# A change to a kernel

A Trainium2 kernel in raw Bass. Each change is traced through the code before it is run; then its result is given, and at the end why.

## The inputs

From the reference program:

~~~python
D_MODEL = 1024
BATCH = 1
SEQ = 256
DEPTH = 2
N_META = 16
BLOCK = 128
PAD = BLOCK - N_META
ROPE_THETA = 10000.0
NORM_EPS = 1e-6
MASK_VALUE = -1e30
MLA_HEADS = 8
MLA_Q_LORA = 256
MLA_KV_LORA = 128
MLA_NOPE = 64
MLA_ROPE = 32
MLA_V = 64
MLA_QK = MLA_NOPE + MLA_ROPE
SB_HEADS = 8
SB_HEAD_DIM = 64
DIFF_HEADS = 4
DIFF_HEAD_DIM = 64
DIFF_V_DIM = 2 * DIFF_HEAD_DIM
N_BRANCHES = 3
MLA_OUT = MLA_HEADS * MLA_V
SB_OUT = SB_HEADS * SB_HEAD_DIM
DIFF_QK = DIFF_HEADS * 2 * DIFF_HEAD_DIM
DIFF_OUT = DIFF_HEADS * DIFF_V_DIM
BRANCH_WIDTH = MLA_OUT + SB_OUT + DIFF_OUT
D_FF = 4 * D_MODEL
IN_SIZES = (MLA_Q_LORA, MLA_KV_LORA, MLA_ROPE,
            SB_OUT, SB_OUT, SB_OUT,
            DIFF_QK, DIFF_QK, DIFF_OUT,
            N_BRANCHES * D_MODEL)
IN_COLS = sum(IN_SIZES)
MOBA_HEAD_DIM = 128
MOBA_HEADS = D_MODEL // (2 * MOBA_HEAD_DIM)
MOBA_BLOCK = 256
MOBA_TOPK = 3
MOBA_QBLOCK = 32
GLA_DV = 128
GLA_HEADS = D_MODEL // (2 * GLA_DV)
GLA_DK = GLA_DV // 2
def setup_inputs(seed=0):
    out = dict(first_inputs(seed))
    for name, value in second_inputs(seed + 1).items():
        if name != "x":
            out[name + "_2"] = value
    return out
def setup_inputs(seed=0):
    import zlib
    import numpy as np
    out = dict(_drawn_inputs(seed))
    spreads = {}
    factors = {'mla_cq_norm_g': 8.0,
     'mla_ckv_norm_g': 6.136,
     'mla_q_norm_g': 8.0,
     'mla_k_norm_g': 7.693,
     'diff_q_norm_g': 3.447,
     'diff_k_norm_g': 3.57,
     'diff_out_norm_g': 3.11,
     'gate_b': 6.011,
     'rpe_bias_2': 10.772,
     'ev_gk_b_2': 8.0,
     'ev_norm_2': 27.923,
     'od_a_log_2': 3.989,
     'od_norm_2': 34.313}
    for name, (base, spread) in spreads.items():
        noise = np.random.default_rng([zlib.crc32(name.encode()), seed]).standard_normal(out[name].shape)
        drawn = base * np.exp(spread * noise) if base else spread * noise
        out[name] = __import__('jax').numpy.asarray(drawn.astype(out[name].dtype))
    for name, factor in factors.items():
        out[name] = (out[name] * factor).astype(out[name].dtype)
    return out
~~~

## The kernel

This version passes the check below. Parts that the changes do not touch are left out, as marked.

~~~python
import math
from contextlib import contextmanager
import numpy as np
import concourse.bass as bass
from concourse import mybir
F32 = mybir.dt.float32
ALU = mybir.AluOpType
ACT = mybir.ActivationFunctionType
AX = mybir.AxisListType.X
P = 128
D = 1024
DC = D // P
# ... lines 13 to 21 left out
SW = T + META + P + META
# ... lines 23 to 26 left out
NE, TOPK, NG = 64, 6, 8
ROUTED_SCALE = 2.5
# ... lines 29 to 32 left out
GROUP = 32
FOUR, HALVES, MOST = (0, 1, 2, 3), (0, 0, 1, 1), (0, 0, 0, 1)
BODY = (HALVES, FOUR, MOST, MOST, HALVES)
BODIES = 5
UNITS = 1 + len(BODY) * BODIES + 1
MORE_TABLES, SHARED_UP, SHARED_DOWN = 2, 3, 4
NOV = SEQ * TOPK // (GROUP + 1)
NU = UNITS + NOV // 2 + 2
# ... lines 41 to 56 left out
def groups():
    n_first, n_most, n_half = 4, 2 * BODIES, 4 * BODIES
    ranks = {"first": iter(range(n_first)), 3: iter(range(n_first, n_first + n_most)),
# ... lines 60 to 69 left out
def shape_constants():
# ... lines 71 to 74 left out
    am, sm = np.zeros((P, SW)), np.zeros((P, SW))
# ... lines 76 to 119 left out
    base = [1 + GROUP * a for _, _, _, a in groups()] + [1 + 2 * GROUP * j + GROUP * a for j, a in more]
# ... lines 121 to 125 left out
    at, out = 0, {}
# ... lines 127 to 147 left out
def dense_parts():
    def wide(name, index, c0, n, rows=D, step=256, r0=0):
        return [(name, index, r0, rows, c0 + s * step, step) for s in range(n)]
    parts = []
    for L in range(DEPTH):
        sb_qk, sb_v, dq, dk, dv, gate = [wide("w_in", L, c0, n) for c0, n in (
            (416, 4), (1440, 2), (1952, 2), (2464, 2), (2976, 2), (3488, 12))]
# ... lines 155 to 164 left out
    shared = [wide(f"sh_w_{n}_2", L, 0, 1) if n != "down" else wide("sh_w_down_2", L, 0, 1, 256, D)
# ... lines 166 to 182 left out
        self.sem, self.n, self.known = nc.alloc_semaphore(name), 0, known.get(name, {})
        self.at, self.turns, self.loop = {}, {}, None
    def up(self, instruction, *what):
        instruction.then_inc(self.sem, 1)
        self.n += 1
        if what:
            self.at[what] = self.n
        return self.n
    def mark(self, *what):
        self.at[what] = self.n
    def of(self, *what):
        return self.known.get(what, 1)
# ... lines 195 to 217 left out
def build(nc, io, out_ap, known):
    te, ve, ac, po, sp = nc.tensor, nc.vector, nc.scalar, nc.gpsimd, nc.sync
    sb = nc.alloc_sbuf_tensor
    PS = nc.alloc_psum_tensor("PS", [P, 8, 512], F32)
# ... lines 222 to 224 left out
    EIDI = sb("EIDI", [P, 4 * NU], mybir.dt.int32)
# ... lines 226 to 229 left out
    MOD = MODS[:, :].rearrange("p (l c) -> p l c", l=DEPTH)
# ... lines 231 to 263 left out
    def cst(name, parts=P):
        a, w = CONST_AT[name]
        return CST[0:parts, a:a + w]
# ... lines 267 to 275 left out
    def ps(*what):
        return PS[:, bank_of.get(what, 0), :]
    ident, ones = cst("ident"), cst("ones")
    ONE = EPSC[:, 2:3]
    S = SEQ
# ... lines 281 to 294 left out
    DQ, DK, DV = area(A2, 3, 8, 64), area(A2 + 1536, 3, 8, 64), area(A2 + 3072, 3, 4, 128)
# ... lines 296 to 375 left out
    M_SC, M_SE, M_WT = ar.get(2, NE), ar.get(2, 72), ar.get(2, NE)
    M_G8, M_GS, M_GM = ar.get(2, 8, 8), ar.get(2, 12), ar.get(2, 8)
    M_M8, M_RP, M_Y = ar.get(2, 8), ar.get(2, 72), ar.get(2, D)
    M_SEL, M_WC = ar.get(2, NE), ar.get(2, 4, 2)
    M_HT, M_XG, M_XT = ar.get(2, D), ar.get(DC, P), ar.get(D)
    M_EX, M_YE = M_HT[:, 0].rearrange("p (h f s) -> p h f s", h=2, f=2), M_HT[:, 1].rearrange("p (q w) -> p q w", q=2)
    M_PM, M_PWT, M_IW = ar.get(2, 4, GROUP), ar.get(2, P), ar.get(NU, 2)
    M_RKG, M_WTG = ar.get(2, 4 * NU), ar.get(2, 4 * NU)
    M_TURN, M_RKT, M_ONE = ar.get(2 * S), ar.get(S), ar.get(4 * UNITS)
# ... lines 385 to 389 left out
    M_PM1, M_WC1 = ar.get(2, 4, GROUP), ar.get(2, 4, 2)
    tokens = [nc.dram_tensor(f"tokens{L}", (SEQ, D), F32, kind="Internal").ap() for L in range(DEPTH)]
# ... lines 392 to 401 left out
    B_GU, B_X, B_D = 4, 5, (6, 7)
    def summed(c):
        return PS[:, c // 2, c % 2 * S:(c % 2 + 1) * S]
    def weights(L, e):
# ... lines 406 to 424 left out
        before = done.n
# ... lines 426 to 432 left out
    def tensor_program():
        PE, VE, AC = PES[0], VES[0], ACS[0]
# ... lines 435 to 438 left out
        def mm(out, lhsT, rhs, start=True, stop=True):
            return te.matmul(out, lhsT, rhs, start=start, stop=stop, skip_group_check=True)
# ... lines 441 to 443 left out
        def bank(what, *readers):
            while turn[0] % 8 in held:
                turn[0] += 1
            b = turn[0] % 8
            turn[0] += 1
            for done, label in owed[b]:
                te.wait_ge(done.sem, done.of(*label))
            owed[b] = [(done, what) for done in readers]
            assert what not in bank_of, what
            bank_of[what] = b
            return PS[:, b, :]
# ... lines 455 to 468 left out
        def feature_steps(what, src, kc, width, n_slots, readers, fresh=None):
            for s in range(n_slots):
                n, slot = uses[0], take(kc, 256)
                for j in range(2):
                    label = what + (2 * s + j,)
                    o = bank(label, readers(2 * s + j))
                    for k in range(kc):
                        if fresh and s == 0 and j == 0:
                            te.wait_ge(VE.sem, VE.of(*fresh, k))
# ... lines 478 to 540 left out
        def first_layer(L):
# ... lines 542 to 571 left out
            gate = feature_steps(("gate", L), H[:, :, lo:T], DC, T - lo, 12, lambda j: AC if j < 2 else reader(j))
# ... lines 573 to 621 left out
            beside = in_turn((sb_v, 3), (gate, 1), (sb_v, 3), (gate, 3))
# ... lines 623 to 639 left out
            beside = beside_sb(tokens("dq"), tokens("dk"), tokens("dv"), no_products(), no_products(), gate,
# ... lines 641 to 790 left out
        def even_mixer():
# ... lines 792 to 800 left out
            for h in range(4):
                o = bank(("even rb", h), reader(h))
                PE.up(mm(o, E_RPB[0:32, h, :], cst("bucket_rev", 32)), "even rb", h)
# ... lines 804 to 859 left out
            def moba():
# ... lines 861 to 864 left out
                def turn(h):
                    te.wait_ge(VE.sem, VE.of("moba probs", h))
                    o = bank(("moba turned", h), VE)
                    for c in range(3):
                        m = transposed(o[:, c * P:(c + 1) * P], E_PB[h % 2][:, c * P:(c + 1) * P])
                    PE.up(m, "moba turned", h)
# ... lines 871 to 889 left out
                for h in range(4):
                    te.wait_ge(VE.sem, VE.of("moba turned", h))
# ... lines 892 to 917 left out
        def odd_mixer():
# ... lines 919 to 945 left out
            def prepare(u):
# ... lines 947 to 949 left out
                r, cum = HALF[u], cst("cum")
# ... lines 951 to 953 left out
                for p in range(2):
                    for j, (w, x) in enumerate(((cum, O_GD), (cst("chunk_ones"), O_GD), (ident, O_BETA))):
# ... lines 956 to 958 left out
                for q in range(2):
                    o = bank(("gb", u, q), AC)
                    for h in range(4):
                        j = 4 * q + h
                        m = mm(o[:, h * P:(h + 1) * P], O_GD[:, u, j:j + 1].broadcast_to([P, P]), cum)
                    PE.up(m, "gb", u, q)
                one = lambda x, e, p: x[r, e // 4, head(e, p):head(e, p) + 1].broadcast_to([CH, CH])
# ... lines 966 to 974 left out
                by_tokens("k turned", u, O_K)
                yield
                te.wait_ge(VE.sem, VE.of("am", u, 0))
                by_chunk(("am turned", u), lambda e, p: AM[HALF[p], e, :], lambda e, p: ident[HALF[p], HALF[p]], VE)
# ... lines 979 to 1003 left out
            def v_turned(u):
                te.wait_ge(VE.sem, VE.of("silu", 5))
                by_tokens("v turned", u, O_V)
                yield
            def chunks():
                for n, (t, u) in enumerate(CHUNKS):
                    GB, KBG, VB, KEND, KCT, VN, QK, BB, TI, TT, AM, XX = odd_tiles(u)
                    heads = [(h, p) for h in range(4) for p in range(2)]
                    te.wait_ge(VE.sem, VE.of("v turned", u, 1))
# ... lines 1013 to 1056 left out
        def moe_layer(L):
            o = [bank(("router", L, t), AC) for t in range(2)]
            while turn[0] % 8 > 2:
                turn[0] += 1
            product = bank(("shared gate", L), VE)
            held.append(bank_of["shared gate", L])
            gate = take(DC, 256)
            def shared_part(slot, out, f, k0, k1):
# ... lines 1065 to 1077 stand in the diff
                    for done, label in owed[b]:
                        te.wait_ge(done.sem, done.of(*label))
                    owed[b] = []
            for t in range(2):
                for q in range(2):
                    what = ("ht", L, t, q)
                    o = bank(what, AC)
                    for c in range(4):
                        m = transposed(o[:, c * P:(c + 1) * P], H[:, 4 * q + c, t * P:(t + 1) * P])
                    PE.up(m, *what)
            def by_group(o, at, lhs, rhs):
                for t in range(2):
                    m = mm(o[:, at + t * rhs.shape[1]:at + (t + 1) * rhs.shape[1]], lhs[0:NE, t * P:(t + 1) * P], rhs)
                return m
            def numbers(*label, pm=M_PM, wc=M_WC, at=0):
                for t in range(2):
# ... lines 1094 to 1101 stand in the diff
            for t in range(2):
                mm(o[0:NE, 0:1], M_SEL[:, t, :], ones[:, 0:1], start=t == 0, stop=t == 1)
            for t in range(2):
                m = mm(o[0:NE, NE:2 * NE], ones[:, 0:NE], M_SEL[:, t, :], start=t == 0, stop=t == 1)
            PE.up(m, "counts", L)
            o = bank(("turned", L), AC)
            for t in range(2):
                m = transposed(o[0:NE, t * P:(t + 1) * P], M_SEL[:, t, :])
            PE.up(m, "turned", L)
            o = bank(("ranks", L), VE)
# ... lines 1112 to 1123 stand in the diff
                    for t in range(2):
                        m = mm(o[:, c * P:(c + 1) * P], M_HT[:, t, (4 * half + c) * P:(4 * half + c + 1) * P],
                               M_PM[:, t].rearrange("p g s -> p (g s)"), start=t == 0, stop=t == 1)
                PE.up(m, "first x", L, half)
            held.extend(B_D)
            te.wait_ge(AC.sem, AC.of("ht", L, 1, 1))
            te.wait_ge(VE.sem, VE.of("picked 0", L))
            first_x(0)
            te.wait_ge(VE.sem, VE.of("weights", L))
            o = bank(("weights turned", L), AC)
# ... lines 1134 to 1150 stand in the diff
                    m = transposed(PS[:, B_X, c * P:(c + 1) * P], M_XT[:, (4 * half + c) * P:(4 * half + c + 1) * P])
                PE.up(m, *what)
            def spread(kind):
                if kind == HALVES:
                    return [(0, 2 * GROUP, 0), (2 * GROUP, 2 * GROUP, 1)]
                return [(GROUP * g, GROUP, x) for g, x in enumerate(kind)]
            def gate_up(kind, slots, what, fresh=False):
# ... lines 1158 to 1163 stand in the diff
                            m = mm(PS[at:at + n, B_GU, g * 256:(g + 1) * 256], M_XG[:, k, at:at + n], w[x][:, k, :],
                                   start=k == 0, stop=k == DC - 1)
                    PE.up(m, *what, g)
                    if fresh and g == 0:
                        rest_of_gate()
            def down(kind, slots, what):
                w = [slots(2, x).rearrange("p (k w) -> p k w", k=2) for x in sorted(set(kind))]
                for q in range(2):
                    for f in range(2):
                        for at, n, x in spread(kind):
                            m = mm(PS[at:at + n, B_D[q], :], M_HB[:, f, at:at + n], w[x][:, f, 512 * q:512 * q + 512],
# ... lines 1175 to 1180 left out
            def turn_hidden(what):
                for f in range(2):
                    m = transposed(PS[:, B_D[0], f * P:(f + 1) * P], M_HM[:, f * P:(f + 1) * P])
                PE.up(m, *what)
            def slots(u, extra=0):
                def slot(which, x):
                    n = LOADS.index((which, u if which < 2 else u - 1, x))
# ... lines 1188 to 1190 left out
            def more_tables():
                te.wait_ge(VE.sem, VE.of("more groups", L))
                o, n = PS[:, B_X, :], M_MORE.shape[1]
                by_group(o, 0, M_RKO, M_MORE[0:NE])
                by_group(o, 2 * n, M_TURN[:, S:2 * S], M_MORE[0:NE])
                PE.up(mm(o[:, 4 * n:5 * n], index, M_MORE[0:NE]), "more groups", L)
            def shared_up():
                te.wait_ge(shared_up_landed, 16 * (L + 1))
                slot = SHU.rearrange("p (k w) -> p k w", k=DC)
                shared_part(slot, PS[:, B_X, :], 0, 0, DC)
                PE.up(shared_part(slot, PS[:, B_X, :], 1, 0, DC), "shared up", L)
            def shared_down():
# ... lines 1203 to 1206 left out
                PE.up(m, "shared down", L)
            def unit(what, kind, last, slots, landings, at, u):
# ... lines 1209 to 1212 left out
                if u == 0:
                    held.clear()
                    settle(*range(8))
# ... lines 1216 to 1219 left out
                if last:
                    te.wait_ge(AC.sem, at(AC, what + ("turned before",)))
                    te.wait_ge(VE.sem, at(VE, what + ("numbers before",)))
# ... lines 1223 to 1227 left out
                if u == SHARED_UP:
                    te.wait_ge(VE.sem, VE.of("shared hidden", L))
# ... lines 1230 to 1236 left out
                te.wait_ge(VE.sem, at(VE, what + ("chosen",)))
# ... lines 1238 to 1241 left out
                numbers(*what, "numbers")
# ... lines 1243 to 1246 left out
            def excess():
                te.wait_ge(VE.sem, VE.of("excess", L))
                mm(PS[0:NE, B_D[1], 4:5], before[0:NE, 0:NE], M_COL[0:NE, 4:5])
                PE.up(mm(PS[:, B_D[1], 5:6], ones[0:NE, :], M_COL[0:NE, 4:5]), "excess", L)
            free = uses[0] - 4
            settle(B_GU)
            static = lambda done, label: done.of(*label)
            for u in range(UNITS - 1):
# ... lines 1255 to 1257 left out
            with repeat(te, PE, turns, "more", L) as i:
                unit(("more", L), HALVES, HALVES, slots(UNITS - 1, 16 * i), 16 * UNITS + 16 * i,
                     lambda done, label: done.of(*label) + done.turns_of("more", L) * i, UNITS - 1)
            te.wait_ge(VE.sem, VE.of("before more", L) + VE.turns_of("more", L) * turns)
            te.wait_ge(AC.sem, AC.of("before more", L) + AC.turns_of("more", L) * turns)
            def last_slot(which, x):
                n = LOADS.index((which, UNITS - 1, x))
# ... lines 1265 to 1267 left out
        def moe_end(L, turns, last_down):
            te.wait_ge(VE.sem, VE.of("last weights", L))
            last_down()
            te.wait_ge(tokens_landed[L], 16 * UNITS + 16 * turns)
# ... lines 1272 to 1286 left out
        for L in range(DEPTH):
# ... lines 1288 to 1291 left out
        PE, VE, AC = PES[1], VES[1], ACS[1]
# ... lines 1293 to 1295 left out
        PE, VE, AC = PES[2], VES[2], ACS[2]
        moe_end(1, turns, last_down)
    def vector_program():
        PE, VE, AC = PES[0], VES[0], ACS[0]
        def own():
            ve.wait_ge(VE.sem, VE.so_far())
        def copy(what, dst, src):
            ve.wait_ge(PE.sem, PE.of(*what))
            VE.up(ve.tensor_copy(dst, src), *what)
# ... lines 1305 to 1308 left out
        def even_steps(what, n, dst):
            for c in range(n):
                if c % 2 == 0:
                    copy(what + (c,), *dst(c, ps(*what, c)))
                yield
        def even_tokens(what, n_slots, tiles, dst, quarter=None, leave=()):
            for s in range(n_slots):
                for t, (t0, n) in enumerate(tiles):
# ... lines 1317 to 1323 left out
                    elif t % 2 == 0:
                        copy(what + (s, t), *dst(s, t, ps(*what, s, t)[0:n, 0:256]))
                    yield
        def norm_rope(what, TMt, gain, d, nope, cos, sin, work, L):
# ... lines 1328 to 1335 left out
            VE.up(ve.tensor_tensor(fl, fl, sc1.unsqueeze(2).broadcast_to([P, 24, d]), ALU.mult))
            own()
            VE.up(ve.tensor_tensor(fl, fl, gain.unsqueeze(1).broadcast_to([P, 24, d]), ALU.mult))
            x1, x2 = TMt[:, :, :, nope:nope + hf], TMt[:, :, :, nope + hf:d]
            cb = cos.rearrange("p (t d) -> p t d", t=3).unsqueeze(2).broadcast_to([P, 3, 8, hf])
            sbn = sin.rearrange("p (t d) -> p t d", t=3).unsqueeze(2).broadcast_to([P, 3, 8, hf])
# ... lines 1342 to 1350 left out
            VE.up(ve.tensor_tensor(x1, t4[0], t4[1], ALU.subtract))
# ... lines 1352 to 1356 left out
        def softmax(what, scale, dst, s):
            ve.wait_ge(PE.sem, PE.of(*what))
            n, segments = wide(what[1]), asked(what[1])
            VE.up(ve.scalar_tensor_tensor(dst[:, 0:n], ps(*what)[:, 0:n], scale, cst("causal_add")[:, 0:n], ALU.mult, ALU.add), *what)
# ... lines 1361 to 1365 left out
            VE.up(ve.reciprocal(ST[:, s + 6:s + 6 + len(segments)], ST[:, s + 3:s + 3 + len(segments)]))
        def turned(what, par):
            ve.wait_ge(PE.sem, PE.of(*what, "turned"))
# ... lines 1369 to 1383 left out
        def first_layer(L):
# ... lines 1385 to 1388 left out
            copy(("cq", L, 0), CQ[:, 0, :], ps("cq", L, 0)[:, 0:T])
            copy(("cq", L, 2), CQ[:, 2, :], ps("cq", L, 2)[:, 0:T])
# ... lines 1391 to 1409 left out
            VE.up(ve.tensor_tensor(LAM[:, 4:5], LAM[:, 3:4], LAM[:, 2:3], ALU.subtract))
# ... lines 1411 to 1419 left out
            for t, (t0, n) in enumerate(TILES[1:], 1):
                copy(("uq", L, t, 0), QTM[0:n, t, 0:4, :], ps("uq", L, t, 0)[0:n, 0:384].rearrange("p (h d) -> p h d", h=4))
# ... lines 1422 to 1432 left out
            VE.up(ve.tensor_copy(KTM[:, :, :, 64:96], KR.unsqueeze(2).broadcast_to([P, 3, 8, 32])), "k whole", L)
# ... lines 1434 to 1436 left out
                        ve.wait_ge(PE.sem, PE.of("gate", L, c))
                        VE.up(ve.tensor_scalar(gates(c)[:, 0, lo:T], ps("gate", L, c)[:, 0:T - lo], col("gate_b", 24 * L + c), None, ALU.add),
                              "gate", L, c)
                    yield
            gate = gate_steps()
            run(norm_rope("q", QTM, row("mla_q_norm_g", 96 * L, 96 * L + 96), 96, 64, cst("mla_cos"), cst("mla_sin"), WORK, L))
# ... lines 1443 to 1448 left out
            beside = in_turn((sb_v, 3), (gate, 1), (sb_v, 3), (gate, 3))
# ... lines 1450 to 1466 left out
            beside = beside_sb(
# ... lines 1468 to 1560 left out
            ve.wait_ge(AC.sem, AC.of("c by rows", L, 1))
# ... lines 1562 to 1593 left out
        def norms_with_modulations():
            edges = (("mix", 0, 0, 3), ("ffn", 0, 1, 0), ("mix", 1, 1, 3))
            own()
            for e, (n, l, L, which) in enumerate(edges):
                g, b = cols(f"ln_{n}_g_2", 8 * l, DC), cols(f"ln_{n}_b_2", 8 * l, DC)
                by = MOD[:, L, 8 * which + 8:8 * which + 16]
# ... lines 1600 to 1632 left out
        def even_mixer():
# ... lines 1634 to 1687 left out
            def gla():
# ... lines 1689 to 1711 left out
                for h in range(4):
                    ve.wait_ge(PE.sem, PE.of("gla a", h))
                    VE.up(ve.tensor_tensor(E_ATM[:, h], ps("gla a", h)[:, 0:2 * CH].rearrange("p (t c) -> p t c", t=2),
                                           cst("gla_causalT").unsqueeze(1).broadcast_to([P, 2, CH]), ALU.mult), "gla a", h)
                    if h % 2:
                        yield
                for h in range(4):
                    og = E_OG[:, h, :].rearrange("p (t r c) -> p t r c", t=2, r=2)
                    copy(("gla o", h, 0), og[:, :, 0, :], ps("gla o", h, 0)[:, 0:2 * CH].rearrange("p (t c) -> p t c", t=2))
# ... lines 1721 to 1726 left out
                for n in range(4):
# ... lines 1728 to 1733 left out
                    VE.up(ve.tensor_tensor(E_STA, E_STA, E_DL[:, :, n:n + 1].broadcast_to([P, 2, P]), ALU.mult))
# ... lines 1735 to 1756 left out
        def odd_mixer():
# ... lines 1758 to 1767 left out
            def every(name, a=0):
                at = CONST_AT[name][0] + a
                return CST[:, at:at + CH].unsqueeze(1).broadcast_to(short)
            def decay_inputs():
                copy(("ba",), O_BA.rearrange("p a b -> p (a b)"), ps("ba")[:, 0:32])
                own()
                VE.up(ve.tensor_tensor(O_GD, O_BA[:, :, 8:16], row("od_dt_bias_2", 0, 8).unsqueeze(1).broadcast_to([P, 2, 8]), ALU.add), "dt")
# ... lines 1775 to 1780 left out
                VE.up(ve.tensor_tensor(O_GD, O_GD, O_EA.unsqueeze(1).broadcast_to([P, 2, 8]), ALU.mult))
# ... lines 1782 to 1809 left out
            def prepare(u):
                GB, KBG, VB, KEND, KCT, VN, QK, BB, TI, TT, AM, XX = odd_tiles(u)
                GC, EK, BE, BG = [O_SMALL[:, u, 8 * j:8 * j + 8] for j in range(4)]
                copy(("gc", u), O_SMALL[:, u, 0:24], ps("gc", u)[:, 0:24])
                own()
                VE.up(ve.tensor_tensor(EK, EK, GC, ALU.subtract), "ek", u)
                yield
                each = GC.unsqueeze(2).broadcast_to(short)
# ... lines 1818 to 1820 left out
                VE.up(ve.tensor_tensor(XX, XX, each, ALU.subtract), "dt log", u)
# ... lines 1822 to 1836 left out
                for t in range(2):
                    es = slice(4 * t, 4 * t + 4)
                    kp = heads(ps("k turned", u, t))
                    ve.wait_ge(PE.sem, PE.of("k turned", u, t))
                    VE.up(ve.tensor_tensor(KBG[:, es, :], kp, BG[:, es].unsqueeze(2).broadcast_to([P, 4, P]), ALU.mult))
                    VE.up(ve.tensor_tensor(KEND[:, es, :], kp, EK[:, es].unsqueeze(2).broadcast_to([P, 4, P]), ALU.mult), "k turned", u, t)
                yield
                VE.up(ve.tensor_tensor(TT, every("chunk_ident"), AM, ALU.subtract), "tt", u, 0)
                ve.wait_ge(PE.sem, PE.of("am turned", u))
                own()
                VE.up(ve.tensor_tensor(AM, BB, every("levelT", CH), ALU.mult), "am", u, 1)
                VE.up(ve.tensor_tensor(TI, every("chunk_ident"), eight(ps("am turned", u)), ALU.subtract), "am turned", u)
# ... lines 1849 to 1854 left out
                for s in range(1, 6):
# ... lines 1856 to 1859 left out
                    if s < 5:
                        ve.wait_ge(PE.sem, PE.of("tt", u, s))
                        VE.up(ve.tensor_tensor(TI, TI, eight(ps("ti", u, s)), ALU.subtract), "ti", u, s)
                    ve.wait_ge(PE.sem, PE.of("tt", u, s))
                    VE.up(ve.tensor_tensor(TT, TT, eight(ps("tt", u, s)), ALU.subtract), "tt", u, s)
                    yield
                copy(("kct", u, 0), KCT[:, 0:4, :], heads(ps("kct", u, 0)))
                yield
            def v_turned(u):
                VB, BE = odd_tiles(u)[2], O_SMALL[:, u, 16:24]
                for t in range(2):
                    es = slice(4 * t, 4 * t + 4)
                    ve.wait_ge(PE.sem, PE.of("v turned", u, t))
                    VE.up(ve.tensor_tensor(VB[:, es, :], heads(ps("v turned", u, t)), BE[:, es].unsqueeze(2).broadcast_to([P, 4, P]),
                                           ALU.mult), "v turned", u, t)
# ... lines 1875 to 1882 left out
            def chunks():
                decayed = odd_tiles(0)[1]
                for n, (t, u) in enumerate(CHUNKS):
# ... lines 1886 to 1896 left out
                    if n < 2:
# ... lines 1898 to 1900 left out
                        VE.up(ve.tensor_tensor(decayed.rearrange("q (p h) c -> q p h c", p=2), O_STATE.rearrange("q (p h) c -> q p h c", p=2),
                                               last.broadcast_to([P, 2, 4, P]), ALU.mult))
# ... lines 1903 to 1926 left out
        def moe_layer(L):
            rb = row("moe_router_b_2", NE * L, NE * L + NE)
            VE.up(ve.tensor_scalar(M_NUM, cst("iota"), -float(OUTSIDE), None, ALU.add))
            for t in range(2):
                VE.up(ve.tensor_copy(M_WC[:, t, :, 0], cst("token")[:, t:t + 1].broadcast_to([P, 4])))
                VE.up(ve.tensor_copy(M_WC1[:, t, :, 0], cst("token")[:, t:t + 1].broadcast_to([P, 4])))
# ... lines 1933 to 1937 left out
            VE.up(ve.tensor_tensor(M_SE[:, :, 0:NE], M_SC, rb.unsqueeze(1).broadcast_to([P, 2, NE]), ALU.add))
# ... lines 1939 to 1953 left out
            VE.up(ve.tensor_tensor(se, se, M_GM.unsqueeze(3).broadcast_to([P, 2, NG, 8]), ALU.subtract))
# ... lines 1955 to 1962 left out
            VE.up(ve.tensor_tensor(M_WT, M_SEL, M_SC, ALU.mult))
            sm = M_M8[:, :, 0:1]
            own()
            VE.up(ve.tensor_reduce(sm, M_WT, AX, ALU.add))
# ... lines 1967 to 1970 left out
            VE.up(ve.scalar_tensor_tensor(KEYC, o[:, 0:1], float(NE), cst("key_col", NE), ALU.mult, ALU.add))
            VE.up(ve.scalar_tensor_tensor(M_KEY[0:NE], o[:, NE:2 * NE], float(NE), cst("key_row", NE), ALU.mult, ALU.add))
# ... lines 1973 to 1978 left out
            VE.up(ve.tensor_scalar(M_ONE[0:NE], cst("rank_of", NE), RANK, None, ALU.is_equal))
            ve.wait_ge(PE.sem, PE.of("ranks", L))
            ve.wait_ge(AC.sem, AC.of("turned", L))
            VE.up(ve.scalar_tensor_tensor(M_RKT[0:NE], ps("ranks", L)[0:NE, 0:S], 1.0, M_TURN[0:NE, 0:S], ALU.add, ALU.mult), "ranks", L)
            VE.mark("sorted", L)
            def pick(p, pm, *label):
                VE.up(ve.tensor_tensor(pm, cst("iota")[:, 0:GROUP].unsqueeze(1).unsqueeze(1).broadcast_to([P, 2, 4, GROUP]),
                                       M_RKG[:, :, bass.ds(p * 4, 4)].unsqueeze(3).broadcast_to([P, 2, 4, GROUP]), ALU.is_equal), *label)
            def weigh(p, wc, *label):
                VE.up(ve.tensor_copy(wc[:, :, :, 1], M_WTG[:, :, bass.ds(p * 4, 4)]), *label)
            def numbers_kept(p, *label, at=0):
                VE.up(ve.tensor_copy(M_IW[:, bass.ds(p, 1), :], PS[:, B_D[1], at:at + 2]), *label)
            def numbers(p, column, made, *label, at=0):
                o = PS[:, B_D[1], at:at + 2]
                ve.tensor_scalar(M_IX[:, column:column + 1], o[:, 0:1], float(OUTSIDE), None, ALU.add).then_inc(made, 1)
                numbers_kept(p, *label, at=at)
            o = ps("by group", L)
            n = 4 * UNITS
            ve.wait_ge(PE.sem, PE.of("ranks by group", L))
            VE.up(ve.tensor_tensor(M_RKG[:, :, 0:n], o[:, 0:2 * n].rearrange("p (t g) -> p t g", t=2),
# ... lines 1999 to 2015 stand in the diff
            ve.wait_ge(PE.sem, PE.of("numbers 0", L))
            numbers(1, 1, first_numbered[L], "numbers 1", L, at=2)
            numbers_kept(0, "numbers 0", L)
            n_first, n_most, n_half = 4, 2 * BODIES, 4 * BODIES
            VE.up(ve.tensor_scalar(A, RANK, float(n_first + n_most + n_half), float(GROUP), ALU.is_lt, ALU.mult))
            VE.up(ve.tensor_scalar(B, RANK, float(n_first + n_most), float(GROUP), ALU.is_lt, ALU.mult))
# ... lines 2022 to 2025 left out
            VE.up(ve.tensor_tensor(OFF, A, PAST, ALU.subtract))
            own()
            VE.up(ve.tensor_tensor(PAST, CNT, OFF, ALU.subtract))
            own()
            VE.up(ve.tensor_scalar(M_ABOVE[0:NE], cst("above", NE), PAST, None, ALU.is_lt))
# ... lines 2031 to 2033 left out
            gp = ps("shared gate", L).rearrange("p (f s) -> p f s", f=2)
            up = PS[:, B_X, :].rearrange("p (f s) -> p f s", f=2)
            ve.wait_ge(AC.sem, AC.of("shared sigmoid", L))
            VE.up(ve.tensor_tensor(ex, ex, gp, ALU.mult), "shared gate", L)
            n_more = 4 * (NU - UNITS)
            def excess_tables():
                o = PS[:, B_D[1], :]
                ve.wait_ge(PE.sem, PE.of("excess", L))
                VE.up(ve.tensor_copy(FROM, o[0:NE, 4:5]))
                VE.up(ve.tensor_scalar(M_EVEN, cst("more_entry")[:, 0:n_more:4], o[:, 5:6], None, ALU.is_lt))
# ... lines 2044 to 2047 left out
                VE.up(ve.tensor_scalar(M_MORE[0:NE], cst("more_entry", NE), FROM, None, ALU.is_ge))
                own()
                VE.up(ve.tensor_scalar(M_BELOW[0:NE], cst("more_entry", NE), TO, None, ALU.is_ge))
# ... lines 2051 to 2053 left out
                VE.up(ve.tensor_tensor(M_MORE[0:NE], M_MORE[0:NE], M_BELOW[0:NE], ALU.subtract))
                VE.up(ve.tensor_scalar(M_RKO[0:NE], M_RKT[0:NE], OFF, None, ALU.subtract), "more groups", L)
                VE.up(ve.tensor_copy(NTI[:, L:L + 1], M_NT[:, 1:2]), "turns", L)
            def more_tables():
                o = PS[:, B_X, :]
                ve.wait_ge(PE.sem, PE.of("more groups", L))
                VE.up(ve.tensor_tensor(M_RKG[:, :, 4 * UNITS:4 * NU], o[:, 0:2 * n_more].rearrange("p (t g) -> p t g", t=2),
                                       cst("base")[:, 4 * UNITS:4 * NU].unsqueeze(1).broadcast_to([P, 2, n_more]), ALU.subtract))
                VE.up(ve.tensor_copy(M_WTG[:, :, 4 * UNITS:4 * NU], o[:, 2 * n_more:4 * n_more].rearrange("p (t g) -> p t g", t=2)))
                VE.up(ve.tensor_copy(EIDI[:, 4 * UNITS:4 * NU], o[:, 4 * n_more:5 * n_more]), "entries", L)
            def shared_hidden():
                ve.wait_ge(PE.sem, PE.of("shared up", L))
                VE.up(ve.tensor_tensor(hb, ex, up, ALU.mult), "shared hidden", L)
# ... lines 2067 to 2069 left out
            def pair(what, p, before, at, u):
                VE.at[what + ("numbers before",)] = VE.n
# ... lines 2072 to 2074 left out
                pick(p + 2, M_PM)
                weigh(p + 2, M_WC, *what, "chosen")
# ... lines 2077 to 2084 left out
                if before:
                    for q in range(2):
                        ve.wait_ge(PE.sem, at(PE, what + ("d", q)))
                        VE.up(ve.tensor_copy(M_YE[:, q, :], PS[:, B_D[q], :]), *what, "ye", q)
                ve.wait_ge(PE.sem, at(PE, what + ("numbers",)))
                numbers(p + 2, 0, numbered[L], *what, "numbers")
# ... lines 2091 to 2094 left out
            for u in range(UNITS - 1):
# ... lines 2096 to 2098 left out
            with repeat(ve, VE, turns, "more", L) as i:
                pair(("more", L), i + (UNITS - 1), True, lambda done, label: done.of(*label) + done.turns_of("more", L) * i, UNITS - 1)
            ve.wait_ge(PE.sem, PE.of("before more", L) + PE.turns_of("more", L) * turns)
            ve.wait_ge(AC.sem, AC.of("before more", L) + AC.turns_of("more", L) * turns)
            return lambda: weights_turned(turns + (UNITS - 2))
        def moe_end(L, last_weights):
            last_weights()
            VE.mark("last weights", L)
            ve.wait_ge(PE.sem, PE.of("last down", L, 0))
            VE.up(ve.tensor_copy(M_YE[:, 0, :], PS[:, B_D[0], :]), "last ye", L)
# ... lines 2109 to 2120 left out
        for L in range(DEPTH):
            first_layer(L)
        VE.mark("even h")
        for L, q in ((0, 4), (1, 1), (1, 4)):
# ... lines 2125 to 2129 left out
        PE, VE, AC = PES[1], VES[1], ACS[1]
# ... lines 2131 to 2133 left out
        PE, VE, AC = PES[2], VES[2], ACS[2]
        moe_end(1, last_weights)
    def scalar_program():
        PE, VE, AC = PES[0], VES[0], ACS[0]
        Copy, Exp, Ln, Square, Abs, Sigmoid = ACT.Copy, ACT.Exp, ACT.Ln, ACT.Square, ACT.Abs, ACT.Sigmoid
        def own():
            if AC.n:
                ac.wait_ge(AC.sem, AC.so_far())
        def act(dst, src, f, bias=0.0, scale=1.0):
            return ac.activation(dst, src, f, bias=bias, scale=scale)
        def copy(what, dst, src):
            ac.wait_ge(PE.sem, PE.of(*what))
            AC.up(act(dst, src, Copy), *what)
# ... lines 2147 to 2151 left out
        def odd_steps(what, n, dst):
            for c in range(n):
                if c % 2 == 1:
                    copy(what + (c,), *dst(c, ps(*what, c)))
                yield
        def all_steps(what, n, dst):
            for c in range(n):
                copy(what + (c,), *dst(c, ps(*what, c)))
                yield
        def odd_tokens(what, n_slots, tiles, dst):
            for s in range(n_slots):
                for t, (t0, n) in enumerate(tiles):
                    if t % 2 == 1:
                        copy(what + (s, t), *dst(s, t, ps(*what, s, t)[0:n, 0:256]))
                    yield
        def norm_rope(what, TMt, d, work, L, between=iter(())):
# ... lines 2168 to 2186 left out
        def turned(what, par):
            ac.wait_ge(PE.sem, PE.of(*what, "turned"))
            AC.up(act(PT1[par], ps(*what, "rest")[:, 0:384], Copy), *what, "rest")
        def first_layer(L):
            lo = META if L == DEPTH - 1 else 0
            inverse_root(("x", L), ("x square sums", L), T, D)
            copy(("cq", L, 1), CQ[:, 1, :], ps("cq", L, 1)[:, 0:T])
# ... lines 2194 to 2211 left out
            for t, (t0, n) in enumerate(TILES[1:], 1):
                copy(("uq", L, t, 1), QTM[0:n, t, 4:8, :], ps("uq", L, t, 1)[0:n, 0:384].rearrange("p (h d) -> p h d", h=4))
# ... lines 2214 to 2227 left out
                        ac.wait_ge(PE.sem, PE.of("gate", L, c))
                        AC.up(act(gates(c)[:, 0, lo:T], ps("gate", L, c)[:, 0:T - lo], ACT.Identity, col("gate_b", 24 * L + c)), "gate", L, c)
# ... lines 2230 to 2235 left out
            def turned_q():
                for g in range(8):
                    copy(("qt", L, g), QT[0:96, g, lo:T], ps("qt", L, g)[0:96, lo:T])
# ... lines 2239 to 2244 left out
            for g in range(1, 8, 2):
                copy(("kt", L, g), KT[0:96, g, :], ps("kt", L, g)[0:96, 0:T])
            sb_v = odd_tokens(("sb v", L), 2, TILES, lambda s, t, o: (
                SVT[0:TILES[t][1], t, 4 * s:4 * s + 4, :], o.rearrange("p (h d) -> p h d", h=4)))
            beside = in_turn((sb_v, 3), (gate, 1), (sb_v, 3), (gate, 3))
            for h in range(MLA_H + 1):
                if h < MLA_H:
                    exponentials(("mla", L, h), WA[h % 2], 10 * (h % 2))
                advance(beside, BESIDE_MLA[h])
                if h > 0:
                    turned(("mla", L, h - 1), (h - 1) % 2)
# ... lines 2256 to 2261 left out
            beside = beside_sb(put("dq", DQ), put("dk", DK), put("dv", DV),
# ... lines 2263 to 2265 left out
            for h in range(SB_H + 1):
# ... lines 2267 to 2278 left out
                advance(beside, BESIDE_SB[h])
                if h > 0:
                    turned(("sb", L, h - 1), (h - 1) % 2)
            for h in range(DF_H + 1):
# ... lines 2283 to 2287 left out
                if h > 0:
                    turned(("df", L, h - 1), (h - 1) % 2)
# ... lines 2290 to 2308 left out
            for q in range(2):
                copy(("c by rows", L, q), CROW[:, 512 * q:512 * q + 512], ps("c by rows", L, q))
# ... lines 2311 to 2347 left out
        def even_mixer():
# ... lines 2349 to 2352 left out
            for h in (1, 3):
                copy(("even rb", h), E_RB[:, h, :], ps("even rb", h))
            def moba():
# ... lines 2356 to 2373 left out
                for h in range(4):
                    copy(("moba out", h), E_MIX[:, h, :], ps("moba out", h)[:, 0:S])
                yield
            def gla():
# ... lines 2378 to 2397 left out
                for h in range(4):
                    og = E_OG[:, h, :].rearrange("p (t r c) -> p t r c", t=2, r=2)
                    copy(("gla o", h, 1), og[:, :, 1, :], ps("gla o", h, 1)[:, 0:2 * CH].rearrange("p (t c) -> p t c", t=2))
# ... lines 2401 to 2418 left out
        def odd_mixer():
# ... lines 2420 to 2437 left out
            def raw():
                for c in range(24):
# ... lines 2440 to 2443 left out
                    copy(("odd qkv", c), O_RAW[c % 4][:, 3:], ps("odd qkv", c)[:, 0:S])
# ... lines 2445 to 2471 left out
            def prepare(t):
# ... lines 2473 to 2488 left out
                for s in range(1, 6):
                    copy(("ax", t, s), XX, eight(ps("ax", t, s)))
                    yield
                    yield
                copy(("kct", t, 1), KCT[:, 4:8, :], heads(ps("kct", t, 1)))
                yield
            def gated():
                for t in range(2):
                    ac.wait_ge(PE.sem, PE.of("v turned", t, 1))
# ... lines 2498 to 2503 left out
            def chunks():
                for n, (t, r) in enumerate(CHUNKS):
                    yield
                    copy(("vn", t, r), odd_tiles(r)[5][:, 0:4, :], heads(ps("vn", t, r)))
# ... lines 2508 to 2528 left out
        def moe_layer(L):
# ... lines 2530 to 2533 left out
            for t in range(2):
                for q in range(2):
                    copy(("ht", L, t, q), M_HT[:, t, 512 * q:512 * q + 512], ps("ht", L, t, q))
            copy(("turned", L), M_TURN[0:NE, 0:S], ps("turned", L)[0:NE, 0:S])
            def x_half(half, label, bank):
                AC.up(act(M_XG[:, 4 * half:4 * half + 4, :], bank.rearrange("p (c s) -> p c s", c=4), Copy), *label)
# ... lines 2540 to 2548 stand in the diff
            def pair(what, at):
                AC.at[what + ("x1 read before",)] = AC.n - (0 if what == ("unit", L, 0) else 1)
                AC.at[what + ("turned before",)] = AC.n
                ac.wait_ge(PE.sem, at(PE, what + ("gu", 1)))
                AC.up(act(M_HM, PS[:, B_GU, 0:256], Sigmoid), *what, "sigmoid")
                for half in range(2):
# ... lines 2555 to 2557 left out
                AC.up(act(M_HB, PS[:, B_D[0], 0:2 * P].rearrange("p (f s) -> p f s", f=2), Copy), *what, "hb")
            static = lambda done, label: done.of(*label)
            for u in range(UNITS - 1):
# ... lines 2561 to 2568 left out
        def moe_end(L):
            ac.wait_ge(PE.sem, PE.of("last down", L, 1))
            AC.up(act(M_YE[:, 1, :], PS[:, B_D[1], :], Copy), "last ye", L)
# ... lines 2572 to 2585 left out
        for L in range(DEPTH):
# ... lines 2587 to 2590 left out
        PE, VE, AC = PES[1], VES[1], ACS[1]
# ... lines 2592 to 2594 left out
        PE, VE, AC = PES[2], VES[2], ACS[2]
        moe_end(1)
    def gpsimd_program():
        PE, VE, AC = PES[0], VES[0], ACS[0]
        for L in range(DEPTH):
# ... lines 2600 to 2615 left out
        def moe_layer(L):
# ... lines 2617 to 2636 left out
            with po.Fori(0, UNITS - 1) as i:
# ... lines 2638 to 2644 left out
        for L in range(DEPTH):
            moe_layer(L)
    def sync_program():
# ... lines 2648 to 2695 left out
        def moe_layer(L, count, mixer_ends):
# ... lines 2697 to 2701 left out
            def entry(at):
                return sp.value_load(EIDI[0:1, bass.ds(at, 1)], min_val=0, max_val=NE - 1)
# ... lines 2704 to 2706 left out
            for which, u, x in gate_up_loads(0, HALVES) + gate_up_loads(1, HALVES)[0:2]:
                fill(n, weights(L, 2 * u + x)[which])
# ... lines 2709 to 2711 left out
            while n < len(LOADS):
                which, u, x = LOADS[n]
                if n == 10:
# ... lines 2715 to 2717 left out
                    sp.wait_ge(VE.sem, VE.of("by group", L))
                if n == MORE_AT:
                    break
                src = weights(L, 2 * u + x)[which] if u < 2 else weights_at(L, entry(4 * u + unit_kind(u).index(x)))[which]
# ... lines 2722 to 2734 left out
            with sp.Fori(0, turns) as i:
                for j, (which, u, x) in enumerate(gate_up_loads(UNITS - 1, HALVES) + down_loads(UNITS - 2, HALVES)):
# ... lines 2737 to 2739 left out
            for x in range(2):
                src = weights_at(L, entry(turns * 4 + (4 * (UNITS - 2) + 2 * x)))[2]
# ... lines 2742 to 2744 left out
        for L in range(DEPTH):
# ... lines 2746 to 2800 left out
~~~

## The check

Each version is built for the chip and then run in the instruction-level simulator with its race detector on. The run must end, and the outputs must be finite and agree with the reference within bounds. A version can fail by a data race, a semaphore race, a deadlock, NaN or inf, wrong values, a read of memory that it has not written, or a refusal by the build. The simulator fills memory that was never written with NaN and refuses most reads of bytes that still belong to an earlier tile.

## Change 1, to the kernel above

~~~diff
--- before.py
+++ after.py
@@ -1065,13 +1065,10 @@
                 for k in range(k0, k1):
                     m = mm(out[:, f * S:(f + 1) * S], slot[:, k, f * P:(f + 1) * P], H[:, k, 0:S], start=k == 0, stop=k == DC - 1)
                 return m
-            beside = 3
             for k in range(DC):
                 te.wait_ge(AC.sem, AC.of("moe h", L, k))
                 for t in range(2):
                     m = mm(o[t][:, 0:NE], H[:, k, t * P:(t + 1) * P], RTR[:, L, k, :], start=k == 0, stop=k == DC - 1)
-                if k < beside:
-                    shared_part(gate, product, 0, k, k + 1)
             PE.up(m, "router", L)
             def settle(*banks):
                 for b in banks:
@@ -1094,8 +1091,7 @@
                     for g in range(4):
                         m = mm(PS[GROUP * g:GROUP * (g + 1), B_D[1], at:at + 2], pm[:, t, g, :], wc[:, t, g, :], start=t == 0, stop=t == 1)
                 PE.up(m, *label)
-            shared_part(gate, product, 0, beside, DC)
-            shared_part(gate, product, 1, 0, 2)
+            shared_part(gate, product, 0, 0, DC)
             te.wait_ge(VE.sem, VE.of("selected", L))
             before = cst("before")
             o = bank(("counts", L), VE)
@@ -1112,12 +1108,13 @@
             mm(o[0:NE, 0:P], M_SEL[:, 0, :], before)
             mm(o[0:NE, P:2 * P], M_SEL[:, 0, :], ones, stop=False)
             PE.up(mm(o[0:NE, P:2 * P], M_SEL[:, 1, :], before, start=False), "ranks", L)
-            shared_part(gate, product, 1, 2, 3)
+            shared_part(gate, product, 1, 0, 2)
             index = cst("index", NE).broadcast_to([NE, P])
             te.wait_ge(VE.sem, VE.of("sorted", L))
             groups_of = bank(("by group", L), VE)
             PE.up(by_group(groups_of, 0, M_RKT, M_ONE[0:NE]), "ranks by group", L)
-            shared_part(gate, product, 1, 3, 5)
+            PE.up(mm(groups_of[:, 8 * UNITS:12 * UNITS], index, M_ONE[0:NE]), "by group", L)
+            shared_part(gate, product, 1, 2, 4)
             def first_x(half):
                 o = bank(("first x", L, half), AC)
                 for c in range(4):
@@ -1134,17 +1131,17 @@
             for t in range(2):
                 m = transposed(o[0:NE, t * P:(t + 1) * P], M_WT[:, t, :])
             PE.up(m, "weights turned", L)
-            PE.up(mm(groups_of[:, 8 * UNITS:12 * UNITS], index, M_ONE[0:NE]), "by group", L)
-            te.wait_ge(AC.sem, AC.of("weights turned", L))
-            o = bank(("group weights", L), AC)
-            PE.up(by_group(o, 0, M_TURN[:, S:2 * S], M_ONE[0:NE]), "group weights", L)
             first_x(1)
-            settle(B_D[1])
-            te.wait_ge(VE.sem, VE.of("chosen 1", L))
-            numbers("numbers 1", L, pm=M_PM1, wc=M_WC1, at=2)
-            numbers("numbers 0", L)
+            def first_numbers():
+                te.wait_ge(AC.sem, AC.of("weights turned", L))
+                o = bank(("group weights", L), AC)
+                PE.up(by_group(o, 0, M_TURN[:, S:2 * S], M_ONE[0:NE]), "group weights", L)
+                settle(B_D[1])
             def rest_of_gate():
-                PE.up(shared_part(gate, product, 1, 5, DC), "shared gate", L)
+                te.wait_ge(VE.sem, VE.of("chosen 1", L))
+                numbers("numbers 1", L, pm=M_PM1, wc=M_WC1, at=2)
+                numbers("numbers 0", L)
+                PE.up(shared_part(gate, product, 1, 4, DC), "shared gate", L)
                 used()
             def gather(half, what):
                 for c in range(4):
@@ -1158,6 +1155,8 @@
                 for g in range(2):
                     w = [slots(g, x).rearrange("p (k w) -> p k w", k=DC) for x in sorted(set(kind))]
                     for k in range(DC):
+                        if fresh and g == 0 and k == 4:
+                            first_numbers()
                         if fresh and g == 0 and k % 4 == 0:
                             te.wait_ge(AC.sem, AC.of("first x", L, k // 4))
                         for at, n, x in spread(kind):
@@ -1999,17 +1998,17 @@
                                    cst("base")[:, 0:n].unsqueeze(1).broadcast_to([P, 2, n]), ALU.subtract))
             own()
             pick(0, M_PM, "picked 0", L)
-            pick(1, M_PM1)
-            own()
-            VE.up(ve.tensor_scalar(sm, sm, 1e-20, None, ALU.add))
-            own()
-            VE.up(ve.reciprocal(sm, sm))
-            own()
-            VE.up(ve.tensor_scalar(sm, sm, ROUTED_SCALE, None, ALU.mult))
-            own()
-            VE.up(ve.tensor_tensor(M_WT, M_WT, sm.broadcast_to([P, 2, NE]), ALU.mult), "weights", L)
             ve.wait_ge(PE.sem, PE.of("by group", L))
             VE.up(ve.tensor_copy(EIDI[:, 0:n], o[:, 2 * n:3 * n]), "by group", L)
+            pick(1, M_PM1)
+            own()
+            VE.up(ve.tensor_scalar(sm, sm, 1e-20, None, ALU.add))
+            own()
+            VE.up(ve.reciprocal(sm, sm))
+            own()
+            VE.up(ve.tensor_scalar(sm, sm, ROUTED_SCALE, None, ALU.mult))
+            own()
+            VE.up(ve.tensor_tensor(M_WT, M_WT, sm.broadcast_to([P, 2, NE]), ALU.mult), "weights", L)
             ve.wait_ge(AC.sem, AC.of("group weights", L))
             weigh(1, M_WC1)
             weigh(0, M_WC, "chosen 1", L)
@@ -2540,9 +2539,9 @@
             ac.wait_ge(PE.sem, PE.of("first x", L, 0))
             x_half(0, ("first x", L, 0), ps("first x", L, 0))
             copy(("weights turned", L), M_TURN[0:NE, S:2 * S], ps("weights turned", L)[0:NE, 0:S])
-            copy(("group weights", L), M_WTG[:, :, 0:4 * UNITS], ps("group weights", L)[:, 0:8 * UNITS].rearrange("p (t g) -> p t g", t=2))
             ac.wait_ge(PE.sem, PE.of("first x", L, 1))
             x_half(1, ("first x", L, 1), ps("first x", L, 1))
+            copy(("group weights", L), M_WTG[:, :, 0:4 * UNITS], ps("group weights", L)[:, 0:8 * UNITS].rearrange("p (t g) -> p t g", t=2))
             ac.wait_ge(PE.sem, PE.of("shared gate", L))
             ac.wait_ge(tokens_stored[L], 32)
             AC.up(act(M_EX[:, 0], ps("shared gate", L).rearrange("p (f s) -> p f s", f=2), Sigmoid), "shared sigmoid", L)
~~~

### Trace

1. Hunks in order.
 - PE router loop: the `beside = 3` gate products leave the loop.
 - PE after `numbers`: `shared_part(gate, product, 0, 0, DC)` runs whole; the first two k of f=1 move later.
 - PE around `by group`: f=1 is split 0-2, 2-4. The `"by group"` matmul into `groups_of[:, 8 * UNITS:12 * UNITS]` moves up, directly behind `"ranks by group"`.
 - PE after `weights turned`: group weights, `settle(B_D[1])` and both `numbers` go into `first_numbers` and `rest_of_gate`; `first_x(1)` now precedes group weights.
 - `gate_up`: with `fresh`, at g=0 and k=4, it calls `first_numbers()`.
 - VE: the EIDI copy, with its wait on `"by group"`, moves ahead of `pick(1, M_PM1)` and the weight arithmetic.
 - ACT: the `group weights` copy moves behind `x_half(1)`.

2. Does the shared gate still accumulate correctly? DC is 8. f=0 runs k=0..7 in one call, with start at 0 and stop at 7. Then f=1 runs 0-1, 2-3, 4-7, with start at k=0. The f=1 start clears the bits of the whole bank, but f=0 is finished by then and its data stays. Each k occurs exactly once. `held.append(bank_of["shared gate", L])` keeps other tiles out of the bank. All H chunks were waited for in the router loop. Closed.

3. Which banks do the reordered `bank()` calls take? `while turn[0] % 8 > 2` puts the product at p in {0, 1, 2}.
 - p=0: ht 1-4, counts 5, turned 6, ranks 7, by group 1. Then 6 and 7 are held; first x 0 takes 2, weights turned 3, first x 1 takes 4, group weights 5.
 - p=1: ht 2-5, counts 6, turned 7, ranks 0, by group 2, first x 0 takes 3, weights turned 4, first x 1 takes 5, group weights 0.
 - p=2: ht 3-6, counts 7, turned 0, ranks 1, by group 3, first x 0 takes 4, weights turned 5, first x 1 takes 0, group weights 1.

 Could group weights land in B_GU = 4 while the gate accumulation is open there? In none of the three cases. For p=0 first x 1 sits in bank 4, and `settle(B_GU)` before the units waits for its ACT read. The by-group bank is not taken again in this stretch. Closed.

4. Is there a cycle? The chain for unit 0 runs as follows.
 - PE issues first x 0 after `picked 0`, then weights turned after VE `weights`, then first x 1.
 - ACT copies first x 0, weights turned and first x 1, then waits for group weights.
 - PE gate_up at k=0 waits on ACT first x 0. At k=4 it waits on ACT weights turned and issues group weights. Only then does it wait on ACT first x 1, which ACT reaches before group weights.
 - ACT copies group weights. VE passes `ve.wait_ge(AC.sem, AC.of("group weights", L))`, weighs, and marks `chosen 1`.
 - PE reaches `rest_of_gate` after g=0, passes `chosen 1`, and issues numbers 1, numbers 0 and shared gate.

 VE's moved wait on PE `"by group"` precedes `"weights"`. PE issues `"by group"` before it waits for `picked 0` or `weights`, so that wait can be met. No cycle appears in the printed lines. The unprinted opening of `unit` (1209-1212) is not judged.

5. Does `numbers` inside `rest_of_gate` disturb the open gate group? Its output is B_D[1] = 7, and the shared gate's bank is 0, 1 or 2. `settle(B_D[1])` runs in `first_numbers`, earlier on the queue. VE reads columns 2:4 and 0:2 only after `PE.of("numbers 0", L)`, the later of the two, so no PE write into bank 7 remains among these when VE reads. M_PM1 and M_WC1 are written before `chosen 1`. Closed.

6. Are the moved `"by group"` operands ready? M_ONE is written before `"sorted"` on VE, and PE waits on `"sorted"` before `groups_of`. `index` is a constant. Columns 8·27=216 to 12·27=324 fit in 512 and do not overlap the ranks in 0:216. Its start flag clears bits only, and the ranks are already complete. The values are correct if the accesses are ordered.

7. Are accesses to the `groups_of` bank ordered between engines? PE now does:
 `PE.up(by_group(groups_of, 0, M_RKT, M_ONE[0:NE]), "ranks by group", L)`
 `PE.up(mm(groups_of[:, 8 * UNITS:12 * UNITS], index, M_ONE[0:NE]), "by group", L)`
 No wait stands between them. Let the first raise PE's semaphore to N; the second raises it to N+1. VE does `ve.wait_ge(PE.sem, PE.of("ranks by group", L))`, a wait for N, and then reads `o[:, 0:2 * n]`, n=108, from the same bank into M_RKG. At N the by-group matmul may still be writing columns 216:324, on all 128 partitions, since `index` is broadcast to `[NE, P]`. VE reads all 128 partitions of that bank.

 Does something else hold one back? VE's `PE.of("by group", L)` wait comes after the M_RKG read and after `pick(0, M_PM, "picked 0", L)`. PE waits for nothing from VE until `picked 0`, which follows the by-group matmul in its queue. So neither access is ordered before the other.

8. Do the disjoint columns excuse it? The Trainium skill's page on PSUM states that a TensorE write and a VectorE read on one bank and one 32-partition quadrant collide even at disjoint columns, that the hardware does not arbitrate, and that semaphores must guard by bank × quadrant rather than by address. All four quadrants are shared here.

 What ordered this before? The old by-group matmul stood behind `te.wait_ge(VE.sem, VE.of("weights", L))`, and `weights` is raised after the M_RKG read on VE. The move took the matmul out from behind that wait and put nothing in its place.

9. Remaining places. The EIDI copy waits on `"by group"` itself, and no printed PE write to that bank follows before it. The ACT order matches the new PE order. M_WTG is written by ACT before VE's `weigh`, guarded by `"group weights"`. M_TURN's second half is written by ACT and waited for in `first_numbers`. These close.

10. Weighing: allocation, accumulation and the wait chain hold. The one fault is the unordered PE write against the VE read in the by-group bank. It is in the first MoE layer and repeats in the second. The fault shows as a PSUM bank conflict from the race detector rather than as a wrong number. The forecast is a data race; the residual doubt is whether the simulated timing and the detector treat disjoint columns of one bank as a conflict.

Verdict before the run: it fails with a data race (chance of passing: 13 in 100).

### Result

The version failed with a data race.

~~~text
PsumBankConflict: PSUM bank conflict (core 0): DVE READ(PS) and the earlier PE WRITE(PS) both use PSUM bank 1, partitions 0-31, and nothing orders them: the earlier instruction is PE instruction #3804 and engine DVE is only synchronized with PE instructions through #3803.
Prior Instruction I-4247 :  PE Matmult out=[dt.float32@PS_set+728:[[4096, 128], [1, 108]]] in=[dt.float32@AR_set+9232:[[19608, 64], [1, 108]], dt.float32@CST_set+2691:[[3112, 64], [0, 128]]] start_tensor_calc=True stop_tensor_calc=True tile_size=(64, 128) tile_position=(0, 0)  update:S[pe_done0]++1
Current Instruction I-14256 : DVE TensorTensor wait:S[pe_done0]>=586 out=[dt.float32@AR_set+7632:[[19608, 128], [208, 2], [1, 108]]] in=[dt.float32@PS_set+512:[[4096, 128], [1, 216]], dt.float32@CST_set+2800:[[3112, 128], [0, 2], [1, 108]]] op=AluOpType.subtract  update:S[ve_done0]++1
~~~

## Trying a fix

Step 7 found this fault: DVE's wait for 586 covers PE through #3803, while #3804 writes bank 1 from column 216 (PS_set+728, 108 wide) beside the 216-column read at PS_set+512. The M_RKG read must wait for `"by group"`; one VE line supplies that and leaves the moved matmul in place.

~~~diff
--- before.py
+++ after.py
@@ -1994,5 +1994,5 @@
             o = ps("by group", L)
             n = 4 * UNITS
-            ve.wait_ge(PE.sem, PE.of("ranks by group", L))
+            ve.wait_ge(PE.sem, PE.of("by group", L))
             VE.up(ve.tensor_tensor(M_RKG[:, :, 0:n], o[:, 0:2 * n].rearrange("p (t g) -> p t g", t=2),
                                    cst("base")[:, 0:n].unsqueeze(1).broadcast_to([P, 2, n]), ALU.subtract))
~~~

`"by group"` is the later of the two increments, so its count puts all these PE writes before both VE reads of the bank, in each layer. PE issues it right after `"sorted"`, with no further wait on VE, so no cycle arises. The allocation and the counts stay as they are. The remaining risk is a second fault that the first one hid, in the moved `first_numbers` or in the left-out opening of `unit`. Chance of passing: 87 in 100.

The patched version passed the check.

The run confirms that the wait for `"by group"` ends the conflict and that no second fault shows; no run tested the other hunks alone, and the patched version was not run on a chip. The patch is a cure. VE gives up its M_RKG read beside the by-group matmul. PE could instead issue that matmul behind its wait for `"picked 0"`, raised after the read.

## Why change 1 failed

The rule comes from the message and from the Trainium skill's PSUM page: a TensorE write and a VectorE read of one bank and quadrant must be ordered whatever their columns. In the passing kernel the matmul stood behind PE's waits for VE `"picked 0"` and `"weights"`, both raised after the read. By that page a run on a chip could fail too, with PSUM_COLLISION and wrong data if the accesses overlap in time; this was not run.

The trace in hindsight. The forecast was right. Step 7 decided it, by setting VE's wait for N against the second increment N+1; step 8 supplied the bank rule. Step 8 names only the wait on `weights`; the wait on `picked 0` also stood before the old matmul and also follows the read. The result settles step 10's doubt: the checker does treat disjoint columns of one bank as a conflict. Bank 1 agrees with step 3's case p=0. Step 4 is wrong for p=0 where it says that PE waits on ACT first x 1 only after it has issued group weights: there first x 1 sits in bank 4, so `settle(B_GU)` already makes PE wait for ACT's read of it before the units, as step 3 says. No cycle follows, because ACT reaches that read before its wait for group weights. Step 4 left the unprinted opening of `unit` unjudged; the verdict did not rest on it, and the patched version passed with that opening in place.

To carry over. When a matmul is moved up next to another one in a shared PSUM bank, check every access by another engine, read or write, to the 32-partition quadrants of that bank that the matmul writes: it must either be known finished to PE in front of the matmul, or come only after its engine knows the matmul finished, for instance through a wait for the matmul itself or a later one on PE, even where the columns are disjoint.
